# A change to a kernel

A Trainium2 kernel in raw Bass. Each change is traced through the code before it is run; then its result is given, and at the end why.

## The inputs

From the reference program:

~~~python
D_MODEL = 1024
BATCH = 1
SEQ = 512
DEPTH = 1
DEC_BATCH = 8
DEC_SEQ = 16
PAST_LEN = 256
CHUNK = 64
EPS = 1e-6
ROPE_BASE = 10000.0
RET_HEADS = 8
RET_DK = 64
RET_DV = 64
MLA_HEADS = 8
MLA_NOPE = 64
MLA_ROPE = 32
MLA_V = 64
MLA_Q_RANK = 256
MLA_KV_RANK = 256
Q_BLOCK = 128
RET_QK_W = RET_HEADS * RET_DK
RET_V_W = RET_HEADS * RET_DV
MLA_OUT_W = MLA_HEADS * MLA_V
MIX_W = RET_V_W + MLA_OUT_W
IN_COLS = 2 * RET_QK_W + 2 * RET_V_W + MLA_Q_RANK + MLA_KV_RANK + MLA_ROPE
PEER_HEADS = 8
PEER_N_KEYS = 128
PEER_N_EXPERTS = PEER_N_KEYS * PEER_N_KEYS
PEER_DK = 256
PEER_TOPK = 16
PEER_BLOCK = 256
kernel_name = 'hybrid_retention_mla_peer_stream'
_drawn_inputs = setup_inputs
def setup_inputs(seed: int = 0) -> dict:
    key = jax.random.key(seed)
    ks = jax.random.split(key, 20)
    f32 = jnp.float32
    def nrm(k, shape, scale):
        return jax.random.normal(k, shape, f32) * scale
    def gain(k, shape):
        return 1.0 + 0.02 * jax.random.normal(k, shape, f32)
    return {
        'x_prompt': nrm(ks[0], (BATCH, SEQ, D_MODEL), 1.0),
        'x_sample': nrm(ks[1], (DEC_BATCH, DEC_SEQ, D_MODEL), 1.0),
        'cache_mla_ckv': nrm(ks[2], (DEPTH, DEC_BATCH, PAST_LEN, MLA_KV_RANK), 1.0),
        'cache_mla_krope': nrm(ks[3], (DEPTH, DEC_BATCH, PAST_LEN, MLA_ROPE), 1.0),
        'state_retention': nrm(ks[4], (DEPTH, DEC_BATCH, RET_HEADS, RET_DK, RET_DV), 0.5),
        'ln1_w': gain(ks[5], (DEPTH, D_MODEL)),
        'w_in': nrm(ks[6], (DEPTH, D_MODEL, IN_COLS), D_MODEL ** -0.5),
        'ret_gn_w': gain(ks[7], (DEPTH, RET_V_W)),
        'mla_q_norm_w': gain(ks[8], (DEPTH, MLA_Q_RANK)),
        'mla_w_uq': nrm(ks[9], (DEPTH, MLA_Q_RANK, MLA_HEADS, MLA_NOPE + MLA_ROPE), MLA_Q_RANK ** -0.5),
        'mla_kv_norm_w': gain(ks[10], (DEPTH, MLA_KV_RANK)),
        'mla_w_uk': nrm(ks[11], (DEPTH, MLA_KV_RANK, MLA_HEADS, MLA_NOPE), MLA_KV_RANK ** -0.5),
        'mla_w_uv': nrm(ks[12], (DEPTH, MLA_KV_RANK, MLA_HEADS, MLA_V), MLA_KV_RANK ** -0.5),
        'w_o': nrm(ks[13], (DEPTH, MIX_W, D_MODEL), MIX_W ** -0.5),
        'ln2_w': gain(ks[14], (DEPTH, D_MODEL)),
        'peer_w_q': nrm(ks[15], (DEPTH, D_MODEL, PEER_HEADS * PEER_DK), D_MODEL ** -0.5),
        'peer_sub_keys': nrm(ks[16], (DEPTH, PEER_HEADS, 2, PEER_N_KEYS, PEER_DK // 2), (PEER_DK // 2) ** -0.5),
        'peer_u': nrm(ks[17], (DEPTH, PEER_N_EXPERTS, D_MODEL), D_MODEL ** -0.5),
        'peer_v': nrm(ks[18], (DEPTH, PEER_N_EXPERTS, D_MODEL), PEER_HEADS ** -0.5),
        'lnf_w': gain(ks[19], (D_MODEL,)),
    }
def setup_inputs(seed=0):
    import zlib
    import numpy as np
    out = dict(_drawn_inputs(seed))
    spreads = {}
    factors = {'ret_gn_w': 13.089,
     'mla_q_norm_w': 7.588,
     'mla_kv_norm_w': 2.736,
     'lnf_w': 22.76,
     'ln2_w': 13.378}
    for name, (base, spread) in spreads.items():
        noise = np.random.default_rng([zlib.crc32(name.encode()), seed]).standard_normal(out[name].shape)
        drawn = base * np.exp(spread * noise) if base else spread * noise
        out[name] = jnp.asarray(drawn.astype(out[name].dtype))
    for name, factor in factors.items():
        out[name] = (out[name] * factor).astype(out[name].dtype)
    return out
~~~

## The kernel

This version passes the check below. Parts that the changes do not touch are left out, as marked.

~~~python
from contextlib import ExitStack
import numpy as np
import concourse.bass as bass
from concourse import mybir
F32 = mybir.dt.float32
U32 = mybir.dt.uint32
ALU = mybir.AluOpType
ACT = mybir.ActivationFunctionType
AX_X = mybir.AxisListType.X
P = 128
D_MODEL = 1024
SEQ = 512
# ... lines 13 to 17 left out
HEADS = 8
HD = 64
ROPE = 32
RANK = 256
QD = HD + ROPE
IN_COLS = 4 * HEADS * HD + 2 * RANK + ROPE
PROMPT_TILES = SEQ // P
TILES = PROMPT_TILES + 1
SAMPLE = PROMPT_TILES
KD = D_MODEL // P
KEYS = 128
TOPK = 16
EXPERTS = KEYS * KEYS
HP = 2 * HEADS
PICKS = HEADS * TOPK
PARTS = 2
PART_PICKS = PICKS // PARTS
GROUP = 32
SHARE = P // GROUP
ITEMS = P // SHARE
NGROUPS = TILES * PICKS // GROUP
# ... lines 39 to 45 stand in the diff
OFF_CQ, OFF_CKV, OFF_KPE = 2048, 2304, 2560
MASKED = -1e30
LOWEST = -3.0e38
def boundary(t):
    checks = [("keys", 2, 7), ("keys", 3, 7), ("turn_idx", 0, 2), ("pairs", 1, 3), ("best", 2, 6), ("best", 3, 6),
# ... lines 51 to 54 left out
    out = []
    for i, check in enumerate(checks):
# ... lines 57 to 65 stand in the diff
            + [("ret_norm", 0, 11), ("silu", 0, 14), ("stats", 0, 2), ("latents", 0, 4)]
            + [("turn_c", 0, 3), ("q_rope", 0, 4), ("q_nope", 0, 6), ("q_lat", 0, 6), ("q_lat", 1, 4)]
            + [("attend", i, attend) for i in range(HEADS + 3)]
            + [("values_up", 0, 11), ("turn_mix", 0, 4)]
            + [("w_o", i, 6) for i in range(4)]
            + [("residual", 0, 5), ("norm2", 0, 4), ("turn_x2", 0, 5)]
            + [("query", i, 7) for i in range(6)] + [("query", 6, 9), ("query", 7, 9), ("query", 8, 15)] + boundary(t))
DOTS = 2
UNITS = PICKS // DOTS
# ... lines 75 to 81 stand in the diff
    if t == 0:
        return [EARLY.count((step, i)) for step, i, _ in steps_of(t)]
    shares = [share for _, _, share in steps_of(t)]
    total = ENDS[t] - ENDS[t - 1]
    upto = [round(total * sum(shares[:i]) / sum(shares)) for i in range(len(shares) + 1)]
    return [after - before for before, after in zip(upto, upto[1:])]
def unit_span(t, step):
    before = (0, *ENDS)[t] + sum(slot_units(t)[:step])
# ... lines 90 to 92 left out
def group_at(number, later):
    g, at = divmod(number - later, GROUP_UNITS)
    return g - 1 if at == 0 and 1 <= g <= NGROUPS else None
# ... lines 96 to 135 left out
def build(nc, a, out):
    g_sample = [float(np.exp(v * DEC_SEQ)) for v in log_decay()]
    ctx = ExitStack()
    with ctx:
        def sb(name, shape, dt=F32):
            return ctx.enter_context(nc.sbuf_tensor(name, shape, dt))
        def sem(name):
            return ctx.enter_context(nc.semaphore(name))
# ... lines 144 to 146 left out
        WB = 3
        wblk = sb("wblk", [P, WB, D_MODEL])
        PJ, MIX, R = 0, 3072, 4096
# ... lines 150 to 166 left out
        ident = sb("ident", [P, P])
        ln1 = sb("ln1", [P, KD])
        ln2 = sb("ln2", [P, D_MODEL])
        lnf = sb("lnf", [P, D_MODEL])
# ... lines 171 to 175 left out
        ckvt = keys_all[:, 1024:2048].rearrange("p (k n) -> p k n", k=2)
        krt = keys_all[0:ROPE, 2048:2560]
# ... lines 178 to 184 stand in the diff
        pair_idx = sb("pair_idx", [P, 2, PICKS], U32)
        dots = sb("dots", [P, 2, GROUP])
        wgt = sb("wgt", [P, SHARE, GROUP])
        ssq1 = sb("ssq1", [P, TILES])
        rstd1 = sb("rstd1", [P, TILES])
        stat = sb("stat", [P, 64])
# ... lines 191 to 200 left out
        xt_pair = three(wv(R, 2 * D_MODEL), KD)
        stage = three(wv(R + 2 * D_MODEL, 2 * 512), 2)
# ... lines 203 to 205 left out
        pj = wv(PJ, IN_COLS)
# ... lines 207 to 250 left out
        bj = three(wv(MIX + 896, 128).bitcast(U32), HEADS)
        sm = [wv(R + 6144 + PART_PICKS * i, PART_PICKS) for i in range(8)]
# ... lines 253 to 259 stand in the diff
            return F[i][0:parts, :].rearrange("p (k n) -> p k n", k=8)
        xt_in, xs_in, consts_in, small_in = (sem("xt0_in"), sem("xt_pair_in")), (sem("xs0_in"), sem("xs_in")), (sem("consts0_in"), sem("consts_in")), sem("small_in")
# ... lines 262 to 273 left out
        xt_ok, mm_in, ev_in = sem("xt_ok"), sem("mm_in"), sem("ev_in")
        xt_pair_ok, ev_pj = sem("xt_pair_ok"), sem("ev_pj")
# ... lines 276 to 287 left out
        tr_p, ev_pt, mm_pv, ev_pv = sem("tr_p"), sem("ev_pt"), sem("mm_pv"), sem("ev_pv")
# ... lines 289 to 291 left out
        ms_2, root_2, x2_ok, tr_x2, ev_x2 = sem("ms_2"), sem("root_2"), sem("x2_ok"), sem("tr_x2"), sem("ev_x2")
        ev_pq, mm_ps, ev_ps = sem("ev_pq"), sem("mm_ps"), sem("ev_ps")
# ... lines 294 to 306 stand in the diff
        def pieces(t):
            return [(P * j, min(P, nkeys(t) - P * j)) for j in range((nkeys(t) + P - 1) // P)]
        block = ctx.enter_context(nc.Block())
        @block.sync
        def _(sp):
# ... lines 312 to 322 left out
            sp.wait_ge(mm_in, NIN)
# ... lines 324 to 338 left out
            for t in range(TILES):
                if t == SAMPLE:
                    sp.wait_ge(state_ok, SAMPLE)
# ... lines 342 to 358 left out
                sp.dma_start(hbuf[:, t % 2, :], a["x_all"][P * t:P * t + P, :]).then_inc(xres_in, 16)
                if t - 1 in PAIRED:
                    for i in range(2):
                        sp.wait_ge(stored[i], 48 * (t // 2 + 1))
                    sp.dma_start(pj, proj_d[t // 2]).then_inc(pj_in, 16)
                if t == SAMPLE - 1:
                    sp.wait_ge(ev_s, 2 * SAMPLE)
                    sp.dma_start(dmask[:, :, :], a["d_sample"]).then_inc(dmask_in, 16)
                if t == SAMPLE:
                    sp.wait_ge(new_ckv_out, 16)
                    for b in range(DEC_BATCH + 2):
                        if b < DEC_BATCH:
                            if b >= 2:
                                sp.wait_ge(mm_sc, SAMPLE * HEADS + b - 1)
# ... lines 373 to 375 left out
                        if b >= 2:
                            c = b - 2
                            if c >= 2:
                                sp.wait_ge(mm_pv, SAMPLE * HEADS + c - 1)
# ... lines 380 to 384 left out
                for i in range(KD + HP):
# ... lines 386 to 388 left out
                    src = a["w_o"][P * i:P * i + P, :] if i < KD else a["w_q"][i - KD]
                    sp.dma_start(wblk[:, n % WB, :], src).then_inc(wblk_in[n % WB], 16)
                    if t == SAMPLE - 1 and i == KD + 4:
                        sp.wait_ge(ev_pv, SAMPLE * HEADS)
                        sp.wait_ge(outs_done, 32 * SAMPLE)
                        for h in range(ST_BUFS):
                            sp.dma_start(st_buf[h], a["state"][h]).then_inc(st_landed[h], 16)
                if t in PAIRED:
                    for b in range(IN_BLOCKS):
                        n = block_base(t) + KD + HP + b
                        sp.wait_ge(wblk_used, n - WB + 1)
                        if b < IN_BLOCKS - 1:
                            dst, src = wblk[:, n % WB, :], a["w_in"][b // 4, :, D_MODEL * (b % 4):D_MODEL * (b % 4 + 1)]
                        else:
                            dst, src = wblk[:, n % WB, 0:KD * ROPE], a["w_in_pe"]
                        sp.dma_start(dst, src).then_inc(wblk_in[n % WB], 16)
                        if b == 1:
                            sp.wait_ge(mm_ps, 4 * (t + 1))
                            sp.dma_start(xt_pair, a["x_t"][:, :, P * (t + 1):P * (t + 3)]).then_inc(xt_in[1], 16)
# ... lines 408 to 412 left out
            sp.wait_ge(outs_done, 16 * (1 + SAMPLE + TILES))
# ... lines 414 to 416 left out
        def _(pool):
            for cb, buf in loads:
                if cb in (3, 4):
                    pool.wait_ge(mm_in, cb - 2)
                src = a["w_in"][cb] if cb < 5 else a["w_in_pe"]
                pool.dma_start(win[buf].rearrange("p k n -> p (k n)"), src).then_inc(win_in[buf], 16)
            nc.gpsimd.memset(spread_w[:, :, :], 0.0).then_inc(spread_zero, 1)
            pool.wait_ge(mm_in, NIN)
            pool.wait_ge(sq_done, TILES)
            def wait_slot(place):
                if place >= SLOTS:
                    table, n = slot_user[place - SLOTS]
                    if table == "u":
                        pool.wait_ge(dot_ok, n + 1)
                    else:
                        pool.wait_ge(rows_done, n + 1)
            def gather_u(n):
# ... lines 434 to 437 left out
                nc.gpsimd.indirect_dma_start(row_slot[u_place(n) % SLOTS], None, a["u"],
                                             bass.IndirectOffsetOnAxis(eidx[:, t % 2, pick:pick + 1], 0)
                                             ).then_inc(row_in[u_place(n) % SLOTS], 16)
            def gather_v(n):
                t, item = divmod(n, PICKS)
                if item % PART_PICKS == 0:
                    pool.wait_ge(idx_ok, SHARE * (n // PART_PICKS + 1))
                wait_slot(v_place(n))
                nc.gpsimd.indirect_dma_start(row_slot[v_place(n) % SLOTS], None, a["v"],
                                             bass.IndirectOffsetOnAxis(pair_idx[:, t % 2, item:item + 1], 0)
                                             ).then_inc(row_in[v_place(n) % SLOTS], 16)
# ... lines 449 to 454 left out
        def _(pe):
            mm, tr = nc.tensor.matmul, nc.tensor.transpose
            def project_first(cb, buf):
                pe.wait_ge(win_in[buf], 16 * (1 + (cb in (3, 4))))
                pe.wait_ge(xt_ok, KD)
                if cb >= 4:
                    pe.wait_ge(ev_in, cb - 3)
# ... lines 462 to 465 left out
            for cb, buf in loads:
                project_first(cb, buf)
            pe.wait_ge(consts_in[0], 16 * 5)
            def project(t, b):
                p, cb = t // 2, b // 4
# ... lines 471 to 491 stand in the diff
                    dst = f4(g, HD)
                    for i in range(4):
                        last = tr(dst[:, i, :], qk[:, HD * (4 * g + i):HD * (4 * g + i + 1)], ident[:, :])
# ... lines 495 to 502 left out
            def ret_sums(t):
# ... lines 504 to 511 left out
                if t < SAMPLE:
                    if t >= 1:
                        pe.wait_ge(state_ok, t)
                        for h in range(HEADS):
                            last = mm(f8(3)[:, h, :], q_t[:, h, :], state[:, h, :], start=True, stop=True)
                        last.then_inc(mm_os, 1)
                    for h in range(HEADS):
                        last = mm(f8(0, HD)[:, h, :], kdec[:, HD * h:HD * h + HD], v[:, HD * h:HD * h + HD],
# ... lines 520 to 525 stand in the diff
                mm(F[h % 2][:, :], q_t[:, h, :], st_buf[h % ST_BUFS], start=True, stop=True).then_inc(mm_ss, 1)
                if h >= 1:
                    pe.wait_ge(ev_su, h)
                pe.wait_ge(vm_ok, h + 1)
                mm(F[3][0:HD, :], kdec[:, HD * h:HD * h + HD], vmask[h % 2].rearrange("p b e -> p (b e)"),
                   start=True, stop=True).then_inc(mm_su, 1)
            w4 = w_uq[:, :, :].rearrange("p k (h d) -> p k h d", h=HEADS)
            def turn_c(t):
# ... lines 534 to 538 left out
                for k in range(2):
                    tr(f4(2)[:, k, :], cqn[:, P * k:P * k + P], ident[:, :])
                    tr(f4(2)[:, 2 + k, :], kv_new[:, P * k:P * k + P], ident[:, :])
                tr(F[3][0:ROPE, 0:P], kpe, ident[:, :]).then_inc(tr_c, 1)
            def q_rope(t):
                pe.wait_ge(ev_c, t + 1)
                for k in range(2):
# ... lines 546 to 551 stand in the diff
                        last = mm(f4(1)[half, h // 2, :], w4[:, k, h, 0:HD], cq_t[:, k, :], start=(k == 0), stop=(k == 1))
                last.then_inc(mm_qn, 1)
            def q_lat(t, k):
# ... lines 555 to 593 left out
            def turn_probs(t, u):
# ... lines 595 to 598 left out
                for j, (lo, w) in enumerate(pieces(t)):
                    last = tr(F[2][0:w, P * j:P * j + P], prob[u % 2][:, lo:lo + w], ident[:, :])
                last.then_inc(tr_p, 1)
            def values(t, u):
                n = t * HEADS + u
                pe.wait_ge(ev_pt, n + 1)
                if t == SAMPLE:
                    pe.wait_ge(values_in[u % 2], 32 * (u // 2 + 1))
                if u >= 1:
                    pe.wait_ge(ev_pv, n)
                for k in range(2):
                    for j, (lo, w) in enumerate(pieces(t)):
                        if t < SAMPLE:
                            lhs = ckv[:, j, P * k:P * k + P]
                        else:
                            lhs = ca[u % 2][:, j, P * k:P * k + P] if j < 2 else ca_n[u % 2][:, P * k:P * k + P]
                        last = mm(F[3][:, P * k:P * k + P], lhs, prob_t[u % 2][0:w, P * j:P * j + P],
                                  start=(j == 0), stop=(j == len(pieces(t)) - 1))
                last.then_inc(mm_pv, 1)
            def values_up(t):
                pe.wait_ge(ev_pv, HEADS * (t + 1))
# ... lines 620 to 624 left out
            def turn_mix(t):
                pe.wait_ge(y_ok, t + 1)
                for g in range(2):
                    if g == 1:
                        pe.wait_ge(ev_mo, t + 1)
                    for i in range(4):
                        k = 4 * g + i
                        last = tr(f4(1 + g)[:, i, :], mix[:, P * k:P * k + P], ident[:, :])
                    last.then_inc(tr_mix, 1)
# ... lines 634 to 639 stand in the diff
                    for half, bank in ((0, 3), (1, 0)):
                        last = mm(F[bank][:, :], mix_t[:, k, :], wblk[:, n % WB, 512 * half:512 * half + 512],
                                  start=(k == 0), stop=(k == KD - 1), skip_group_check=True)
# ... lines 643 to 652 stand in the diff
                    pe.wait_ge(ev_x2, 2 * (t + 1))
                g = i // 2
                bank = 3 if g % 2 == 0 else 0
                if g >= 2 and i % 2 == 0:
                    pe.wait_ge(ev_pq, 4 * t + g - 1)
                for hp in (2 * i, 2 * i + 1):
                    n = block_base(t) + KD + hp
                    pe.wait_ge(wblk_in[n % WB], 16 * (n // WB + 1))
                    for k in range(KD):
                        last = mm(f4(bank)[:, hp % 4, :], wblk[:, n % WB, P * k:P * k + P], x2_t[:, k, :],
                                  start=(k == 0), stop=(k == KD - 1))
                    last.then_inc(wblk_used, 1)
            def key_scores(t, g):
# ... lines 666 to 671 stand in the diff
                    hp = 4 * g + i
                    last = mm(f4(1 + g % 2)[:, i, :], pq_t[:, hp, :], subk[:, hp, :], start=True, stop=True)
# ... lines 674 to 690 stand in the diff
                    pe.wait_ge(y_done, t)
                else:
                    pe.wait_ge(ev_in, NIN)
                for c in range(2):
                    last = mm(acc[:, 512 * c:512 * c + 512], ident[:, :], hbuf[:, t % 2, 512 * c:512 * c + 512],
                              start=True, stop=False, skip_group_check=True)
                last.then_inc(sum_ok, 1)
            def add_row(q):
# ... lines 699 to 701 left out
                if i == 0:
                    pe.wait_ge(spread_ok, g + 1)
                pe.wait_ge(row_in[v_place(q) % SLOTS], 16 * (v_place(q) // SLOTS + 1))
                at = 256 * (i % 4) + ROPE * (i // 4)
                for c in range(2):
                    last = mm(acc[ROPE * (i % 4):ROPE * (i % 4) + ROPE, 512 * c:512 * c + 512],
                              spread_w[:, g % 2, at:at + ROPE], row_slot[v_place(q) % SLOTS][:, 512 * c:512 * c + 512],
# ... lines 709 to 715 stand in the diff
            def run_units(t, step):
                for number in unit_span(t, step):
                    unit(number)
            for t in range(TILES):
                for number, (step, i, _) in enumerate(steps_of(t)):
# ... lines 721 to 749 left out
                    elif step == "turn_x2":
                        turn_x2(t)
                    elif step == "query":
                        if i < HEADS:
                            query(t, i)
                        if i >= 2 and i % 2 == 0:
                            key_scores(t, i // 2 - 1)
                    elif step == "project":
# ... lines 758 to 763 stand in the diff
        @block.scalar
        def _(act):
# ... lines 766 to 777 left out
            for cb in range(NIN):
                act.wait_ge(mm_in, cb + 1)
                nc.scalar.activation(pj[:, 512 * cb:512 * cb + width[cb]], banks[cb % 4][:, 0:width[cb]], ACT.Copy,
                                     scale=rstd1[:, 0:1]).then_inc(ev_in, 1)
            def scale_pair(t):
                act.wait_ge(xt_in[1], 16 * (t // 2 + 1))
                for k in range(KD):
                    nc.scalar.activation(xt_pair[:, k, :], xt_pair[:, k, :], ACT.Copy, scale=ln1[:, k:k + 1]
                                         ).then_inc(xt_pair_ok, 1)
            def project(t, cb):
                p, w = t // 2, width[cb]
# ... lines 789 to 799 stand in the diff
                              ).then_inc(stored[cb % 2], 16)
            def turn_qk(t):
# ... lines 802 to 804 left out
                for g in range(4):
                    act.wait_ge(tr_qk, 4 * t + g + 1)
                    dst = (q_t, q_t, k_t, k_t)[g][:, 4 * (g % 2):4 * (g % 2) + 4, :]
                    copy(dst, f4(g, HD)).then_inc(ev_qk, 1)
                nc.scalar.activation(sgm, pj[:, OFF_G:OFF_G + 512], ACT.Exp, scale=-1.0).then_inc(eg_ok, 1)
# ... lines 810 to 814 left out
            def turn_c(t):
# ... lines 816 to 819 left out
                copy(rt, F[3][0:ROPE, 0:P]).then_inc(ev_c, 1)
            def q_nope(t):
                act.wait_ge(mm_qn, t + 1)
                copy(qn_t, f4(1)).then_inc(ev_qn, 1)
            def q_lat(t, k):
                if k == 0:
                    for g, bank in ((0, 3), (1, 0)):
                        act.wait_ge(tr_pe, 2 * t + g + 1)
                        spread_copy(t, qpe_t, slice(4 * g, 4 * g + 4), f4(bank, ROPE)).then_inc(ev_pe, 1)
                for g in range(2):
                    bank = ((1, 2), (3, 0))[k][g]
                    act.wait_ge(mm_ql, 4 * t + 2 * k + g + 1)
                    spread_copy(t, qlat[:, k, :, :], slice(g, HEADS, 2), f4(bank)).then_inc(ev_ql, 1)
            def exps(t, u):
# ... lines 834 to 838 left out
                nc.scalar.activation(prob[u % 2][:, 0:nk], F[u % 2][:, 0:nk], ACT.Exp, scale=SCALE,
                                     bias=stat[:, 24 + u % 2:25 + u % 2],
                                     accum_out=stat[:, 26 + u % 2:27 + u % 2]).then_inc(exp_ok, 1)
# ... lines 842 to 851 left out
            def copy_values(t, u):
                act.wait_ge(mm_pv, t * HEADS + u + 1)
                src = F[3][:, 0:256].rearrange("p (k n) -> p k n", k=2)
                if t < SAMPLE:
                    copy(olat[:, :, u, :], src).then_inc(ev_pv, 1)
                else:
# ... lines 858 to 860 left out
                    last.then_inc(ev_pv, 1)
            def values_up(t):
                act.wait_ge(mm_mo, t + 1)
                copy(mix[:, 512:1024], F[0][:, :]).then_inc(ev_mo, 1)
            def turn_mix(t):
                for g in range(2):
                    act.wait_ge(tr_mix, 2 * t + g + 1)
                    copy(mix_t[:, 4 * g:4 * g + 4, :], f4(1 + g)).then_inc(ev_mix, 1)
            def turn_x2(t):
                for g in range(2):
                    act.wait_ge(tr_x2, 2 * t + g + 1)
                    copy(x2_t[:, 4 * g:4 * g + 4, :], f4(1 + g)).then_inc(ev_x2, 1)
            def copy_queries(t, g):
# ... lines 874 to 876 left out
                copy(pq_t[:, 4 * g:4 * g + 4, :], f4(3 if g % 2 == 0 else 0)).then_inc(ev_pq, 1)
            def copy_key_scores(t, g):
                act.wait_ge(mm_ps, 4 * t + g + 1)
                copy(sc[:, 4 * g:4 * g + 4, :], f4(1 + g % 2)).then_inc(ev_ps, 1)
            def exp_gates(t, part):
                act.wait_ge(bd_ok, PARTS * t + part + 1)
                nc.scalar.activation(sm[1], sm[0], ACT.Exp).then_inc(be_ok, 1)
            def gelu(g):
                act.wait_ge(dot_ok, GROUP * (g + 1))
                nc.scalar.activation(dots[:, g % 2, :], dots[:, g % 2, :], ACT.Gelu).then_inc(gel_ok, 1)
            def fill(g):
                act.wait_ge(tr_w, g + 1)
                if g < 2:
                    act.wait_ge(spread_zero, 1)
                else:
# ... lines 892 to 898 stand in the diff
            def finish(t):
                act.wait_ge(rows_done, PICKS * (t + 1))
                if t >= 1:
                    act.wait_ge(y_out, 16 * t)
                nc.scalar.activation(ybuf[:, :], acc[:, :], ACT.Square, accum_out=stat[:, 36:37]).then_inc(sq_f, 1)
                act.wait_ge(ms_f, t + 1)
                nc.scalar.activation(stat[:, 38:39], stat[:, 37:38], ACT.Sqrt).then_inc(root_f, 1)
# ... lines 906 to 912 stand in the diff
            def run_units(t, step):
                for number in unit_span(t, step):
                    unit(number)
            for t in range(TILES):
                for number, (step, i, _) in enumerate(steps_of(t)):
                    if step == "turn_qk":
                        turn_qk(t)
                    elif step == "silu":
                        act.wait_ge(ms_gn, t + 1)
                        nc.scalar.activation(stat[:, 8:16], stat[:, 0:8], ACT.Sqrt).then_inc(root_gn, 1)
                    elif step == "latents":
                        act.wait_ge(ms_c, t + 1)
                        nc.scalar.activation(stat[:, 18:20], stat[:, 16:18], ACT.Sqrt).then_inc(root_c, 1)
# ... lines 926 to 942 left out
                    elif step == "norm2":
                        act.wait_ge(ms_2, t + 1)
                        nc.scalar.activation(stat[:, 31:32], stat[:, 30:31], ACT.Sqrt).then_inc(root_2, 1)
# ... lines 946 to 958 left out
                    elif step == "project":
                        if i % 4 == 3 or i == IN_BLOCKS - 1:
# ... lines 961 to 966 stand in the diff
        @block.vector
        def _(dve):
            v = nc.vector
            steps = [0]
            def link(ins):
                steps[0] += 1
                ins.then_inc(dve_step, 1)
                dve.wait_ge(dve_step, steps[0])
# ... lines 975 to 990 left out
            for k in range(KD):
                v.tensor_scalar(xt[:, k, :], xt[:, k, :], ln1[:, k:k + 1], None, ALU.mult).then_inc(xt_ok, 1)
# ... lines 993 to 1001 left out
            def rotate_qk(t):
                if t == 0:
                    dve.wait_ge(ev_in, NIN)
                elif t - 1 in PAIRED:
                    dve.wait_ge(picks_ok, PARTS * t)
                    dve.wait_ge(ev_pj, 12 * (t // 2 + 1))
                else:
                    dve.wait_ge(picks_ok, PARTS * t)
# ... lines 1010 to 1016 left out
            def ret_scores(t):
                if t == SAMPLE:
                    dve.wait_ge(dmask_in, 16)
                for g in range(2):
                    dve.wait_ge(mm_s, 2 * t + g + 1)
                    v.tensor_tensor(s_td[g], f4(g), dmask[:, 4 * g:4 * g + 4, :], ALU.mult).then_inc(ev_s, 1)
            def sample_state(h):
# ... lines 1024 to 1029 left out
                v.tensor_tensor(ost[0], f8(h % 2), row(q_sample[:, h, :], HD), ALU.mult).then_inc(ev_ss, 1)
# ... lines 1031 to 1033 left out
                v.scalar_tensor_tensor(st_buf[h % ST_BUFS], st_buf[h % ST_BUFS], g_sample[h], F[3][0:HD, :],
                                       ALU.mult, ALU.add).then_inc(ev_su, 1)
            def ret_norm(t):
# ... lines 1037 to 1039 left out
                else:
# ... lines 1041 to 1049 left out
                    else:
                        link(v.tensor_tensor(state[:, :, :], state[:, :, :], row(s_decay[:, :], HD), ALU.mult))
                        v.tensor_tensor(state[:, :, :], state[:, :, :], f8(0, HD), ALU.add).then_inc(state_ok, 1)
# ... lines 1053 to 1058 left out
                v.tensor_scalar(var, var, 1.0 / HD, EPS, ALU.mult, ALU.add).then_inc(ms_gn, 1)
            def silu(t):
# ... lines 1061 to 1070 left out
                v.tensor_tensor(mix[:, 0:512], ret_o, sgm, ALU.mult).then_inc(y_ok, 1)
# ... lines 1072 to 1080 left out
            def latents(t):
# ... lines 1082 to 1086 left out
                v.scalar_tensor_tensor(kv, pj[:, OFF_CKV:OFF_CKV + RANK], stat[:, 19:20], kvw[:, :],
                                       ALU.mult, ALU.mult).then_inc(c_ok, 1)
                rotate(kpe, pj[:, OFF_KPE:OFF_KPE + ROPE], ktmp, cos32[:, t, :], sin32[:, t, :], 1, ROPE // 2
                       ).then_inc(kpe_ok, 1)
            def maxima(t, u):
# ... lines 1092 to 1099 left out
                v.tensor_scalar(stat[:, 24 + u % 2:25 + u % 2], stat[:, 20 + u % 2:21 + u % 2], -SCALE, None,
                                ALU.mult).then_inc(nm_ok, 1)
            def normalise(t, u):
# ... lines 1103 to 1105 left out
                link(v.reciprocal(stat[:, 28 + u % 2:29 + u % 2], stat[:, 26 + u % 2:27 + u % 2]))
                v.tensor_scalar(prob[u % 2][:, 0:nk], prob[u % 2][:, 0:nk], stat[:, 28 + u % 2:29 + u % 2], None,
                                ALU.mult).then_inc(p_ok, 1)
            def residual(t):
                h = hbuf[:, t % 2, :]
                dve.wait_ge(wblk_used, block_base(t) + KD)
# ... lines 1112 to 1118 stand in the diff
                if t == 0:
# ... lines 1120 to 1126 stand in the diff
                    last = v.max(vals[:, i, 0:8], values_of(i))
                link(last)
# ... lines 1129 to 1149 left out
            def places(t, part):
# ... lines 1151 to 1153 left out
                place = bj[:, heads].rearrange("p h k -> p (h k)")
# ... lines 1155 to 1163 left out
            def gates(t, part):
# ... lines 1165 to 1169 left out
                dve.wait_ge(be_ok, PARTS * t + part + 1)
                link(v.tensor_reduce(stat[:, 48:48 + PART], three(sm[1], PART), AX_X, ALU.add))
                link(v.reciprocal(stat[:, 48:48 + PART], stat[:, 48:48 + PART]))
                v.tensor_tensor(three(gate[:, t % 2, cols], PART), three(sm[1], PART), row(stat[:, 48:48 + PART], TOPK),
                                ALU.mult).then_inc(picks_ok, 1)
            def key_top16(t, g):
                dve.wait_ge(ev_ps, 4 * t + g + 1)
                top16(range(4 * g, 4 * g + 4), lambda i: sc[:, i, :], tv, ti)
            def best(i):
                top16(range(2 * i, 2 * i + 2), lambda i: candf[:, i % PART, :], bv, bj)
            def turn_idx(t, part):
# ... lines 1181 to 1187 stand in the diff
            def weigh(g):
                t, at = divmod(g, PICKS // GROUP)
                cols = slice(GROUP * at, GROUP * at + GROUP)
                dve.wait_ge(gel_ok, g + 1)
                if g >= 1:
# ... lines 1193 to 1206 stand in the diff
                v.tensor_scalar(stat[:, 37:38], stat[:, 36:37], 1.0 / D_MODEL, EPS, ALU.mult, ALU.add
                                ).then_inc(ms_f, 1)
                dve.wait_ge(root_f, t + 1)
                link(v.reciprocal(stat[:, 39:40], stat[:, 38:39]))
                v.scalar_tensor_tensor(ybuf[:, :], acc[:, :], stat[:, 39:40], lnf[:, :],
                                       ALU.mult, ALU.mult).then_inc(y_done, 1)
# ... lines 1213 to 1285 left out
def kernel(**inputs):
# ... lines 1287 to 1295 left out
    arrays.update(
# ... lines 1297 to 1302 left out
        ln2=spread(x["ln2_w"][0]), lnf=spread(x["lnf_w"]),
# ... lines 1304 to 1307 left out
        w_o=con(x["w_o"][0]),
# ... lines 1309 to 1334 left out
~~~

## The check

Each version is built for the chip and then run in the instruction-level simulator with its race detector on. The run must end, and the outputs must be finite and agree with the reference within bounds. A version can fail by a data race, a semaphore race, a deadlock, NaN or inf, wrong values, a read of memory that it has not written, or a refusal by the build. The simulator fills memory that was never written with NaN and refuses most reads of bytes that still belong to an earlier tile.

## Change 1, to the kernel above

~~~diff
--- before.py
+++ after.py
@@ -39,7 +39,7 @@
 PAIRED = (0, 2)
 IN_BLOCKS = 21
 ST_BUFS = 5
-SLOTS = 15
+SLOTS = 16
 LAG = 16
 SCALE = float(QD) ** -0.5
 OFF_Q, OFF_K, OFF_V, OFF_G = 0, 512, 1024, 1536
@@ -57,9 +57,21 @@
         out.append(check)
         out += [("project", b, 4) for b in range(cuts[i], cuts[i + 1])]
     return out + [("turn_idx", 1, 2)] + [("project", b, 7) for b in range(cuts[-1], IN_BLOCKS)]
+WEIGHED_AT = {1: {("ret_sums", 0): 0, ("attend", 5): 1, ("best", 2): 2},
+              2: {("ret_sums", 0): 3, ("attend", 9): 4, ("query", 1): 5, ("project", 8): 6},
+              3: {("ret_sums", 0): 7, ("attend", 6): 8, ("w_o", 3): 9, ("best", 2): 10},
+              4: {("ret_sums", 0): 11, ("attend", 4): 12, ("w_o", 3): 13, ("best", 2): 14}}
+FIRST_LEFT = 15
 def block_base(t):
     return t * (KD + HP) + IN_BLOCKS * sum(s < t for s in PAIRED)
 def steps_of(t):
+    out = []
+    for step, i, share in stages_of(t):
+        out.append((step, i, share))
+        if (step, i) in WEIGHED_AT.get(t, {}):
+            out.append(("weigh", WEIGHED_AT[t][(step, i)], 1))
+    return out
+def stages_of(t):
     attend = (4, 5, 6, 8, 7)[t]
     states = [("state", i, 5) for i in range(HEADS)] if t == SAMPLE else []
     return ([("rotate", 0, 9), ("turn_qk", 0, 6), ("ret_scores", 0, 6), ("ret_sums", 0, 8)] + states
@@ -75,7 +87,7 @@
 GROUP_UNITS = GROUP // DOTS
 V_AFTER = GROUP_UNITS + LAG // DOTS
 ALL_UNITS = UNITS * TILES + V_AFTER
-ENDS = (17, 58, 122, 186, 250)
+ENDS = (17, 62, 128, 190, 254)
 EARLY = ((("pairs", 1), ("best", 3), ("places", 1), ("gates", 1))
          + tuple(("project", b) for b in range(IN_BLOCKS - 9, IN_BLOCKS)) + (("project", 14), ("project", 16), ("project", 18), ("project", 20)))
 def slot_units(t):
@@ -178,7 +190,7 @@
         st_buf = [keys_all[0:HD, 512 * i:512 * i + 512] for i in range(ST_BUFS)]
         state = sb("state", [HD, HEADS, HD])
         hbuf = sb("hbuf", [P, 2, D_MODEL])
-        xn2 = sb("xn2", [P, 2, D_MODEL])
+        xn2 = sb("xn2", [P, D_MODEL])
         ybuf = sb("ybuf", [P, D_MODEL])
         eidx = sb("eidx", [P, 2, PICKS], U32)
         gate = sb("gate", [P, 2, PICKS])
@@ -253,7 +265,16 @@
         eidx_f = [wv(R + 6656 + 256 * i, 256) for i in range(PARTS)]
         F = [ctx.enter_context(nc.psum_tensor(f"F{i}", [P, 512], F32)) for i in range(4)]
         acc = ctx.enter_context(nc.psum_tensor("acc", [P, D_MODEL], F32))
-        W = [ctx.enter_context(nc.psum_tensor(f"W{i}", [P, 512], F32)) for i in range(2)]
+        xps = ctx.enter_context(nc.psum_tensor("xps", [P, D_MODEL], F32))
+        def weigh_bank(g):
+            if g >= FIRST_LEFT:
+                return F[0][:, P * (g % 2):P * (g % 2) + P]
+            t, place = next((t, place) for t in WEIGHED_AT for place in WEIGHED_AT[t] if WEIGHED_AT[t][place] == g)
+            if place[0] == "attend":
+                return F[3][:, 256:256 + P]
+            return F[{"ret_sums": 1, "w_o": 1, "query": 1, "best": 0, "project": 2}[place[0]]][:, 0:P]
+        def weighed(t, step):
+            return next((g + 1 for place, g in WEIGHED_AT.get(t, {}).items() if place[0] in step), None)
         def f4(i, parts=P):
             return F[i][0:parts, :].rearrange("p (k n) -> p k n", k=4)
         def f8(i, parts=P):
@@ -294,13 +315,13 @@
         bd_ok, be_ok, picks_ok = sem("bd_ok"), sem("be_ok"), sem("picks_ok")
         eidx_f_ok, tr_idx, idx_ok = sem("eidx_f_ok"), sem("tr_idx"), sem("idx_ok")
         row_in = [sem(f"row_in{i}") for i in range(SLOTS)]
-        dot_ok, rows_done = sem("dot_ok"), sem("rows_done")
+        xps_ok, dot_ok, rows_done = sem("xps_ok"), sem("dot_ok"), sem("rows_done")
         gel_ok, wgt_ok, tr_w, spread_zero, spread_ok = (sem("gel_ok"), sem("wgt_ok"), sem("tr_w"),
                                                         sem("spread_zero"), sem("spread_ok"))
         sq_f, ms_f, root_f, y_done = sem("sq_f"), sem("ms_f"), sem("root_f"), sem("y_done")
         loads = [(0, 0), (1, 1), (2, 2), (3, 0), (4, 1), (5, 3)]
         NIN = len(loads)
-        banks = [acc[:, 0:512], acc[:, 512:1024], W[0][:, :], W[1][:, :]]
+        banks = [acc[:, 0:512], acc[:, 512:1024], xps[:, 0:512], xps[:, 512:1024]]
         width = [512] * 5 + [ROPE]
         def nkeys(t):
             return P * (t + 1) if t < SAMPLE else PAST + DEC_SEQ
@@ -471,21 +492,23 @@
                 n = block_base(t) + KD + HP + b
                 if b == 0:
                     pe.wait_ge(xt_pair_ok, KD * (p + 1))
-                if b % 4 == 0:
-                    if cb < 2:
-                        pe.wait_ge(ev_ps, 4 * t + 3 + cb)
-                    else:
-                        pe.wait_ge(ev_pj, 12 * p + 2 * (cb - 1))
+                    pe.wait_ge(ev_ps, 4 * (t + 1))
+                elif b % 4 == 0:
+                    pe.wait_ge(ev_pj, 12 * p + 2 * cb)
                 pe.wait_ge(wblk_in[n % WB], 16 * (n // WB + 1))
                 ks = range(2 * (b % 4), 2 * (b % 4) + 2) if cb < 5 else range(KD)
                 for i, k in enumerate(ks):
                     for tile in range(2):
-                        last = mm(F[2 * (cb % 2) + tile][:, 0:width[cb]], xt_pair[:, k, P * tile:P * tile + P],
+                        last = mm(F[tile][:, 0:width[cb]], xt_pair[:, k, P * tile:P * tile + P],
                                   wblk[:, n % WB, width[cb] * i:width[cb] * i + width[cb]],
                                   start=(k == 0), stop=(k == KD - 1), skip_group_check=True)
                 last.then_inc(wblk_used, 1)
             def turn_qk(t):
                 pe.wait_ge(qk_ok, t + 1)
+                if t >= 1:
+                    pe.wait_ge(idx_ok, SHARE * PARTS * t)
+                if t >= 2:
+                    pe.wait_ge(spread_ok, weighed(t - 1, ("best", "project")))
                 if t - 1 in PAIRED:
                     pe.wait_ge(ev_pj, 12 * (t // 2 + 1))
                 for g in range(4):
@@ -520,6 +543,8 @@
                                   start=True, stop=True)
                     last.then_inc(mm_up, 1)
             def sample_state(h):
+                if h == 1:
+                    pe.wait_ge(spread_ok, weighed(SAMPLE, ("ret_sums",)))
                 if h >= 2:
                     pe.wait_ge(ev_ss, h - 1)
                 pe.wait_ge(st_landed[h % ST_BUFS], 16 * (h // ST_BUFS + 1))
@@ -546,6 +571,8 @@
                     last = mm(F[0][:, 0:256], cq_t[:, k, :], w4[:, k, :, HD:QD], start=(k == 0), stop=(k == 1))
                 last.then_inc(mm_pe, 1)
             def q_nope(t):
+                if t >= 1:
+                    pe.wait_ge(spread_ok, weighed(t, ("ret_sums",)))
                 for h in range(HEADS):
                     half = slice(HD * (h % 2), HD * (h % 2) + HD)
                     for k in range(2):
@@ -634,6 +661,8 @@
             def w_o(t, i):
                 if i == 0:
                     pe.wait_ge(ev_mix, 2 * (t + 1))
+                    if t >= 1:
+                        pe.wait_ge(spread_ok, weighed(t, ("attend",)))
                 for k in (2 * i, 2 * i + 1):
                     n = block_base(t) + k
                     pe.wait_ge(wblk_in[n % WB], 16 * (n // WB + 1))
@@ -643,10 +672,12 @@
                     last.then_inc(wblk_used, 1)
             def turn_x2(t):
                 pe.wait_ge(x2_ok, t + 1)
+                if weighed(t, ("w_o",)):
+                    pe.wait_ge(spread_ok, weighed(t, ("w_o",)))
                 for g in range(2):
                     for i in range(4):
                         k = 4 * g + i
-                        last = tr(f4(1 + g)[:, i, :], xn2[:, t % 2, P * k:P * k + P], ident[:, :])
+                        last = tr(f4(1 + g)[:, i, :], xn2[:, P * k:P * k + P], ident[:, :])
                     last.then_inc(tr_x2, 1)
             def query(t, i):
                 if i == 0:
@@ -666,6 +697,8 @@
                 if t == 0 and g == 0:
                     pe.wait_ge(gains_in, 16 * 3)
                 pe.wait_ge(ev_pq, 4 * t + g + 1)
+                if g == 0 and weighed(t, ("query",)):
+                    pe.wait_ge(spread_ok, weighed(t, ("query",)))
                 if g >= 2:
                     pe.wait_ge(ev_ps, 4 * t + g - 1)
                 for i in range(4):
@@ -674,17 +707,15 @@
                 last.then_inc(mm_ps, 1)
             def turn_idx(t, part):
                 pe.wait_ge(eidx_f_ok, PARTS * t + part + 1)
-                if t >= 1:
-                    pe.wait_ge(idx_ok, SHARE * (PARTS * (t - 1) + part + 1))
                 for g in range(2):
-                    last = tr(W[1][:, 256 * part + P * g:256 * part + P * g + P], eidx_f[part][:, P * g:P * g + P],
+                    last = tr(F[3][:, 256 * part + P * g:256 * part + P * g + P], eidx_f[part][:, P * g:P * g + P],
                               ident[:, :])
                 last.then_inc(tr_idx, 1)
             def weigh(g):
                 pe.wait_ge(wgt_ok, g + 1)
-                if g >= 2:
+                if g > FIRST_LEFT:
                     pe.wait_ge(spread_ok, g - 1)
-                tr(W[0][:, P * (g % 2):P * (g % 2) + P], wgt[:, :, :].rearrange("p q k -> p (q k)"), ident[:, :]
+                tr(weigh_bank(g), wgt[:, :, :].rearrange("p q k -> p (q k)"), ident[:, :]
                    ).then_inc(tr_w, 1)
             def first_sum(t):
                 if t >= 1:
@@ -709,7 +740,7 @@
                               start=False, stop=False, skip_group_check=True)
                 last.then_inc(rows_done, 1)
             def unit(number):
-                if group_at(number, 6) is not None:
+                if group_at(number, 6) is not None and group_at(number, 6) >= FIRST_LEFT:
                     weigh(group_at(number, 6))
                 for n in rows_at(number):
                     add_row(n)
@@ -758,6 +789,8 @@
                         project(t, i)
                     elif step == "turn_idx":
                         turn_idx(t, i)
+                    elif step == "weigh":
+                        weigh(i)
                     run_units(t, number)
             for number in units_left():
                 unit(number)
@@ -789,11 +822,11 @@
                 act.wait_ge(wblk_used, block_base(t) + KD + HP + min(4 * cb + 4, IN_BLOCKS))
                 if t == 0 and cb == 0:
                     act.wait_ge(rstd1_ok, 2)
-                nc.scalar.activation(pj[:, 512 * cb:512 * cb + w], F[2 * (cb % 2)][:, 0:w], ACT.Copy,
+                nc.scalar.activation(pj[:, 512 * cb:512 * cb + w], F[0][:, 0:w], ACT.Copy,
                                      scale=rstd1[:, t + 1:t + 2]).then_inc(ev_pj, 1)
                 if 3 * p + cb // 2 > 0:
                     act.wait_ge(stored[cb % 2], 16 * (3 * p + cb // 2))
-                nc.scalar.activation(stage[:, cb % 2, 0:w], F[2 * (cb % 2) + 1][:, 0:w], ACT.Copy,
+                nc.scalar.activation(stage[:, cb % 2, 0:w], F[1][:, 0:w], ACT.Copy,
                                      scale=rstd1[:, t + 2:t + 3]).then_inc(ev_pj, 1)
                 act.wait_ge(ev_pj, 12 * p + 2 * cb + 2)
                 act.dma_start(proj_d[p, :, 512 * cb:512 * cb + w], stage[:, cb % 2, 0:w]
@@ -892,7 +925,7 @@
                     act.wait_ge(rows_done, ITEMS * (g - 1))
                 for q in range(SHARE):
                     part = slice(GROUP * q, GROUP * q + GROUP)
-                    src = W[0][part, P * (g % 2):P * (g % 2) + P].rearrange("p (j x) -> p j x", j=4)[:, :, q:ROPE:SHARE]
+                    src = weigh_bank(g)[part, :].rearrange("p (j x) -> p j x", j=4)[:, :, q:ROPE:SHARE]
                     dst = spread_w[part, g % 2, :].rearrange("p (j x) -> p j x", j=4)[:, :, q:256:ROPE + SHARE]
                     last = copy(dst, src)
                 last.then_inc(spread_ok, 1)
@@ -906,7 +939,7 @@
             def unit(number):
                 if group_at(number, 0) is not None:
                     gelu(group_at(number, 0))
-                if group_at(number, 6) is not None:
+                if group_at(number, 6) is not None and group_at(number, 6) >= FIRST_LEFT:
                     fill(group_at(number, 6))
                 if finish_at(number) is not None:
                     finish(finish_at(number))
@@ -961,6 +994,8 @@
                             project(t, i // 4)
                     elif step == "picks":
                         exp_gates(t, i)
+                    elif step == "weigh":
+                        fill(i)
                     run_units(t, number)
             for number in units_left():
                 unit(number)
@@ -1112,7 +1147,7 @@
                 dve.wait_ge(xres_in, 16 * (t + 1))
                 v.tensor_tensor(h[:, 0:512], h[:, 0:512], F[3][:, :], ALU.add)
                 link(v.tensor_tensor(h[:, 512:1024], h[:, 512:1024], F[0][:, :], ALU.add))
-                link(v.tensor_tensor_reduce(xn2[:, t % 2, :], h, h, 1.0, 0.0, ALU.mult, ALU.add, stat[:, 30:31]))
+                link(v.tensor_tensor_reduce(xn2[:, :], h, h, 1.0, 0.0, ALU.mult, ALU.add, stat[:, 30:31]))
                 v.tensor_scalar(stat[:, 30:31], stat[:, 30:31], 1.0 / D_MODEL, EPS, ALU.mult, ALU.add
                                 ).then_inc(ms_2, 1)
             def norm2(t):
@@ -1120,7 +1155,7 @@
                     dve.wait_ge(gains_in, 16 * 3)
                 dve.wait_ge(root_2, t + 1)
                 link(v.reciprocal(stat[:, 31:32], stat[:, 31:32]))
-                v.scalar_tensor_tensor(xn2[:, t % 2, :], hbuf[:, t % 2, :], stat[:, 31:32], ln2[:, :],
+                v.scalar_tensor_tensor(xn2[:, :], hbuf[:, t % 2, :], stat[:, 31:32], ln2[:, :],
                                        ALU.mult, ALU.mult).then_inc(x2_ok, 1)
             def top16(span, values_of, vals, idx):
                 for i in span:
@@ -1181,7 +1216,7 @@
                 dve.wait_ge(tr_idx, PARTS * t + part + 1)
                 for q in range(SHARE):
                     held = slice(GROUP * q, GROUP * q + GROUP)
-                    src = W[1][held, 256 * part:256 * part + 256].rearrange("p (g j x) -> p g j x", g=2, j=4)
+                    src = F[3][held, 256 * part:256 * part + 256].rearrange("p (g j x) -> p g j x", g=2, j=4)
                     dst = pair_idx[held, t % 2, PART_PICKS * part:PART_PICKS * part + PART_PICKS]
                     v.tensor_copy(dst.rearrange("p (g m j) -> p g j m", g=2, j=4), src[:, :, :, q:ROPE:SHARE]
                                   ).then_inc(idx_ok, 1)
@@ -1193,14 +1228,21 @@
                     dve.wait_ge(tr_w, g)
                 v.tensor_tensor(wgt[:, :, :], mid(dots[:, g % 2, :], SHARE), mid(gate[:, t % 2, cols], SHARE), ALU.mult
                                 ).then_inc(wgt_ok, 1)
+            def first_dot(t):
+                if t >= 1:
+                    dve.wait_ge(dot_ok, PICKS * t)
+                else:
+                    dve.wait_ge(ev_in, NIN)
+                v.tensor_copy(xps[:, :], xn2[:, :]).then_inc(xps_ok, 1)
+                dve.wait_ge(xps_ok, t + 1)
             def dot(n):
                 g, k = divmod(n, GROUP)
                 if n % PICKS == 0:
-                    dve.wait_ge(x2_ok, n // PICKS + 1)
+                    first_dot(n // PICKS)
                 at = u_place(n)
                 dve.wait_ge(row_in[at % SLOTS], 16 * (at // SLOTS + 1))
                 v.tensor_tensor_reduce(row_slot[at % SLOTS], row_slot[at % SLOTS],
-                                       xn2[:, n // PICKS % 2, :], 1.0, 0.0, ALU.mult, ALU.add,
+                                       xps[:, :], 1.0, 0.0, ALU.mult, ALU.add,
                                        dots[:, g % 2, k:k + 1]).then_inc(dot_ok, 1)
             def finish(t):
                 dve.wait_ge(sq_f, t + 1)
~~~

### Trace

1. Hunks in order.
 - `SLOTS` 15→16: one more row slot and one more `row_in` semaphore.
 - `WEIGHED_AT`, `FIRST_LEFT`, `steps_of`/`stages_of`: groups 0–14 are weighed at named steps, each adding a step of share 1.
 - `ENDS`: new unit boundaries.
 - `xn2`: two halves become one.
 - `xps` (2 PSUM banks) replaces `W`; `weigh_bank` and `weighed` are added.
 - `xps_ok` is added; `banks` uses `xps`.
 - PE: `project` uses only F[0]/F[1]; new `spread_ok`/`idx_ok` waits in `turn_qk`, `sample_state`, `q_nope`, `w_o`, `turn_x2`, `key_scores`; `turn_idx` moves to F[3]; `weigh` uses `weigh_bank`; units weigh only g >= 15.
 - ACT: `project` reads F[0]/F[1]; `fill` reads `weigh_bank`, with the same split between steps and units.
 - DVE: `xn2` unindexed, `turn_idx` reads F[3], `first_dot` copies `xn2` to `xps`, `dot` reads `xps`.

2. Space. A row slot holds 1024 fp32, so it adds 4096 bytes per partition if `row_slot` is sized by `SLOTS`; `xn2` drops 4096. Net zero. PSUM: F 4 banks, `acc` 2, `xps` 2, total 8, which is all there is. Semaphores rise by two (`row_in15`, `xps_ok`); the full count is in omitted lines.

3. Operands. `v.tensor_copy(xps[:, :], xn2[:, :])` writes fp32 to PSUM from VectorE, which is legal. `dot` reads one SBUF and one PSUM tensor. The Trainium skill's PSUM page allows VectorE one PSUM tensor input, so this closes.

4. Is `xn2` read before it is written, now that `dot` no longer waits on `x2_ok`? DVE's `norm2` increments `x2_ok`; PE's `turn_x2` waits for it, then `ev_x2`, the query matmuls, `ev_pq`, `mm_ps` and `ev_ps` follow. DVE waits `ev_ps` in `key_top16` before picks of the tile exist. The chain orders the copy after the write.

5. Is the single `xn2` overwritten too soon? A tile has 64 units. Tile 1's first dot is unit 64, inside tile 2's span 62..127, third unit, before `residual(2)`. Tile 2's is unit 128, first of tile 3. Tile 3's is 192, in tile 4's 190..253, third unit. Tile 4's is 256, among the units left. Each copy precedes the next `residual`, and `dve.wait_ge(xps_ok, t + 1)` orders it. Reuse of `xps` waits `dot_ok >= PICKS * t`; for t=0, `ev_in >= NIN` frees the `banks` use. Closed.

6. `project` with two banks: block 0 waits `ev_ps >= 4 * (t + 1)`; cb=1 waits `ev_pj >= 12p + 2`, cb=5 waits 12p+10. Both evacuations of the previous cb count 2, so the F[0]/F[1] reuse is ordered.

7. `turn_idx` in F[3]: the last query use of bank 3 is g=2, read by ACT under `ev_pq`; `key_scores(t, 2)` waits for `ev_pq >= 4t+3` on PE before it. The next tile's `turn_qk` waits `idx_ok >= SHARE * PARTS * t`. Closed.

8. Positions of the weigh steps. Does each fall after the group's gelu and before its rows? ACT's unit runs `gelu(group_at(number, 0))`: `divmod(32, 16)` gives gelu(1) at unit 32, so gelu(g) is at unit 16(g+1). `V_AFTER` = 16 + 8 = 24 and `ALL_UNITS` = 320 + 24, so rows of group g begin at unit 24 + 16g; the body of `rows_at` is omitted, but 640 rows at two a unit end exactly at unit 343. The old `group_at(number, 6)` put the weigh at 22 + 16g, two units earlier, which agrees. `add_row` waits `spread_ok >= g + 1` at a group's first row.

9. Tile 1 by hand. Units 17..61, total 45. Let S be the sum of shares; part of `boundary` is omitted, so S is kept as an unknown. `upto` before a step is round(45 × shares so far / S).
 - `rotate`..`ret_sums`: 9+6+6+8 = 29. Weigh 0 follows; for S between 300 and 340 four units have run, 17..20. gelu(0) was unit 16, rows at 24. This closes for gelu and rows.
 - Weigh share 1 → 30; `ret_norm`..`latents` 31 → 61; `turn_c`..`q_lat` 23 → 84; `attend` 0..5 at 5 each → 114. Weigh 1 stands here.
 - Then 1 + 25 → 140; `values_up`, `turn_mix` 15 → 155; `w_o` 24 → 179; `residual`, `norm2`, `turn_x2` 14 → 193; `query` 42+9+9+15 → 268; `keys` 14, `turn_idx` 2, `pairs` 3, `best 2` 6 → 293. Weigh 2 stands here.

10. Weigh 1 requirement. ACT's `fill(1)` waits `tr_w >= 2`, which needs PE's `weigh(1)`, `wgt_ok >= 2`, and DVE's wait `gel_ok >= 2`. That increment is ACT's own gelu at unit 32, so ACT must have run 16 units (17..32) first: 45 × 114 / S >= 15.5, hence S <= 330.9. Otherwise ACT stands in `fill(1)` ahead of the gelu that releases it.

11. Weigh 2 requirement. Rows of group 2 begin at unit 56, where PE waits `spread_ok >= 3`. That comes from `fill(2)` after PE's own `weigh(2)`, so at most 39 units (17..55) may precede it: 45 × 293 / S <= 39.5, hence S >= 333.8. Otherwise PE stands at unit 56 ahead of its own `weigh(2)`.

12. Can an S satisfy both? No: S <= 330.9 and S >= 333.8 exclude each other. S = 330 gives 5130/330 = 15.5 → 16, fine, and 13185/330 = 39.95 → 40, so unit 56 is ahead of weigh 2. S = 334 gives 15.36 → 15 for weigh 1, so unit 32 comes after `fill(1)`; weigh 2 gets 39.48 → 39. S = 332 fails both. The unknown tail of `boundary` therefore does not rescue tile 1, unless an omitted line reorders the checks ahead of `best 2`. The margin is a few shares, so such a line would matter.

13. Other tiles. In tile 2, 66 units, weigh 5 stands after 218 shares and needs gelu(5), unit 96, done: 35 units, S <= 417. In tile 4, 64 units, weigh 14 stands after 356 shares; rows of group 14 are at unit 248, so at most 58 units and S >= 389.5. With 365 known shares in tile 4 counting the final `turn_idx`, the omitted checks must sum to at least 25. Tile 2 has at least 398 known shares (21 projects at 4 or more), plus 25 gives 423, and 66 × 218 / 423 = 34.0. If both boundaries use the same checks, these disagree as well, pointing the same way.

14. Ranking. Buffers, banks and `xps` reuse close where lines are printed. The fixed positions in `WEIGHED_AT` do not: in tile 1 either ACT waits in `fill(1)` for its own later gelu, or PE waits at unit 56 for its own later `weigh(2)`. Both are waits within an in-order queue, on every schedule. The forecast is a deadlock; the doubt lies in the omitted tail of `boundary` and in `rows_at`.

Verdict before the run: it deadlocks (chance of passing: 27 in 100).

### Result

The version failed with a data race.

~~~text
PsumBankConflict: PSUM bank conflict (core 0): Activation READ(F3) and the earlier PE WRITE(F3) both use PSUM bank 3, partitions 0-31, and nothing orders them: the earlier instruction is PE instruction #655 and engine Activation is only synchronized with PE instructions through #648.
Prior Instruction I-6521 :  PE Matmult out=[dt.float32@F3_set+128:[[512, 128], [1, 128]]] in=[dt.float32@work_set+10560:[[12992, 128], [1, 128]], dt.float32@keys_all_set+384:[[2560, 128], [1, 128]]] start_tensor_calc=False stop_tensor_calc=True tile_size=(128, 128) tile_position=(0, 0)  update:S[mm_pv]++1
Current Instruction I-10673 : ACT TensorCopy wait:S[spread_zero]>=1 out=[dt.float32@spread_w_set+1024:[[2048, 32], [256, 4], [36, 8]]] in=[dt.float32@F3_set+256:[[512, 32], [4, 32]]] 
~~~

## Trying a fix

The current instruction is the ACT copy in `fill(1)`: it writes `spread_w` at 1024 and reads F3 from column 256. The prior one is PE #655, the last `values` matmul, to F3 column 128 with `mm_pv`. `fill(1)` waited for `tr_w >= 2`, so ACT knows PE through #648, and #655 comes after the transpose. `values` waits for `ev_pt` and `ev_pv`, never for `spread_ok`. The fault is `weigh_bank` placing the attend groups in F3: disjoint columns still share a bank. The `w_o` wait is too late. A repair can hold the next `values` for that `spread_ok`. The mirror slip: `weigh` can write F3 while ACT copies the last `values`, so it needs their `ev_pv`. The printed writers of the other weighing banks wait for their reader.

~~~diff
--- before.py
+++ after.py
@@ -627,6 +627,10 @@
                     last = tr(F[2][0:w, P * j:P * j + P], prob[u % 2][:, lo:lo + w], ident[:, :])
                 last.then_inc(tr_p, 1)
+            bank3 = [0, 0]
             def values(t, u):
                 n = t * HEADS + u
+                if bank3[1]:
+                    pe.wait_ge(spread_ok, bank3[1])
+                bank3[:] = [n + 1, 0]
                 pe.wait_ge(ev_pt, n + 1)
                 if t == SAMPLE:
@@ -714,4 +718,7 @@
             def weigh(g):
                 pe.wait_ge(wgt_ok, g + 1)
+                if g + 1 in [weighed(t, ("attend",)) for t in WEIGHED_AT]:
+                    pe.wait_ge(ev_pv, bank3[0])
+                    bank3[1] = g + 1
                 if g > FIRST_LEFT:
                     pe.wait_ge(spread_ok, g - 1)
~~~

F3 now passes from the copied values to the transpose and from the finished fill to the next `values`. The `ev_pv` wait is safe if ACT copies the last values before its fill; #655 had passed such a wait, so that order is likely in every tile. No space or semaphore is added. The larger risk is the deadlock of trace steps 11 and 13: `fill(1)` got its gelu, but weigh 2 may still stand behind unit 56. Chance of passing: 50 in 100.

The patched version deadlocked.

~~~text
DeadlockException: Deadlock detected!
simulate(): machine quiescent with 17 timeline(s) still parked — deadlock:
  core 0 I-10750: parked on SemWait { wait: SyncWait { sync_type: semaphore, id: 232, ant_name: Some("tr_w"), wait_mode: sem_ge_imm, wait_value: Some(3), wait_reg: None }, receive_overhead_ns: 4 }
  core 0 I-12343: parked on SemWait { wait: SyncWait { sync_type: semaphore, id: 209, ant_name: Some("tr_idx"), wait_mode: sem_ge_imm, wait_value: Some(3), wait_reg: None }, receive_overhead_ns: 7 }
  core 0 I-12344: parked on DeviceAcquire { device: Engine { engine: DVE, component: WAIT_STAGE }, role: OTHER, parts: DeviceParts { mask: 65535, mode: 0 } }
  core 0 I-12345: parked on DeviceAcquire { device: Engine { engine: DVE, component: WAIT_STAGE }, role: OTHER, parts: DeviceParts { mask: 65535, mode: 0 } }
[cut]
~~~

### A second try, on top of the first

The race is gone, and the deadlock it hid shows. ACT waits for `tr_w >= 3` in `fill(2)`, DVE for `tr_idx >= 3`; the list is cut before PE. PE likely stands at unit 56, where `add_row(64)` needs `spread_ok >= 3`, ahead of both its `turn_idx(1, 0)` and its own weigh 2: trace step 11. Being ahead of `turn_idx` means 45 x 282 / S rounds to 40, so S <= 321 in tile 1. The same tail makes weighs 10 and 14 late and, likely, 8 and 12; weigh 5 is likely early. Group g needs unit 16g+16 before it and unit 16g+24 after it. `query` 7, `query` 6, `attend` 4 and `attend` 2 meet this. F3 is free once `key_scores(t, 2)` has waited for `ev_pq`; `turn_idx` must then wait for the fill.

~~~diff
--- before.py
+++ after.py
@@ -58,8 +58,8 @@
         out += [("project", b, 4) for b in range(cuts[i], cuts[i + 1])]
     return out + [("turn_idx", 1, 2)] + [("project", b, 7) for b in range(cuts[-1], IN_BLOCKS)]
-WEIGHED_AT = {1: {("ret_sums", 0): 0, ("attend", 5): 1, ("best", 2): 2},
-              2: {("ret_sums", 0): 3, ("attend", 9): 4, ("query", 1): 5, ("project", 8): 6},
-              3: {("ret_sums", 0): 7, ("attend", 6): 8, ("w_o", 3): 9, ("best", 2): 10},
-              4: {("ret_sums", 0): 11, ("attend", 4): 12, ("w_o", 3): 13, ("best", 2): 14}}
+WEIGHED_AT = {1: {("ret_sums", 0): 0, ("attend", 5): 1, ("query", 7): 2},
+              2: {("ret_sums", 0): 3, ("attend", 9): 4, ("query", 6): 5, ("project", 8): 6},
+              3: {("ret_sums", 0): 7, ("attend", 4): 8, ("w_o", 3): 9, ("query", 7): 10},
+              4: {("ret_sums", 0): 11, ("attend", 2): 12, ("w_o", 3): 13, ("query", 7): 14}}
 FIRST_LEFT = 15
 def block_base(t):
@@ -271,7 +271,7 @@
                 return F[0][:, P * (g % 2):P * (g % 2) + P]
             t, place = next((t, place) for t in WEIGHED_AT for place in WEIGHED_AT[t] if WEIGHED_AT[t][place] == g)
-            if place[0] == "attend":
+            if place[0] in ("attend", "query"):
                 return F[3][:, 256:256 + P]
-            return F[{"ret_sums": 1, "w_o": 1, "query": 1, "best": 0, "project": 2}[place[0]]][:, 0:P]
+            return F[{"ret_sums": 1, "w_o": 1, "project": 2}[place[0]]][:, 0:P]
         def weighed(t, step):
             return next((g + 1 for place, g in WEIGHED_AT.get(t, {}).items() if place[0] in step), None)
@@ -508,6 +508,6 @@
                 if t >= 1:
                     pe.wait_ge(idx_ok, SHARE * PARTS * t)
-                if t >= 2:
-                    pe.wait_ge(spread_ok, weighed(t - 1, ("best", "project")))
+                if weighed(t - 1, ("project",)):
+                    pe.wait_ge(spread_ok, weighed(t - 1, ("project",)))
                 if t - 1 in PAIRED:
                     pe.wait_ge(ev_pj, 12 * (t // 2 + 1))
@@ -702,6 +702,4 @@
                     pe.wait_ge(gains_in, 16 * 3)
                 pe.wait_ge(ev_pq, 4 * t + g + 1)
-                if g == 0 and weighed(t, ("query",)):
-                    pe.wait_ge(spread_ok, weighed(t, ("query",)))
                 if g >= 2:
                     pe.wait_ge(ev_ps, 4 * t + g - 1)
@@ -712,4 +710,6 @@
             def turn_idx(t, part):
                 pe.wait_ge(eidx_f_ok, PARTS * t + part + 1)
+                if weighed(t, ("query",)):
+                    pe.wait_ge(spread_ok, weighed(t, ("query",)))
                 for g in range(2):
                     last = tr(F[3][:, 256 * part + P * g:256 * part + P * g + P], eidx_f[part][:, P * g:P * g + P],
~~~

With S at 304 to 321 in tile 1, weigh 2 stands after 35 to 37 units, inside the allowed 32 to 39; weighs 5, 8, 10, 12 and 14 fall inside their windows by the same count. The moved groups share F3 with `turn_idx`, which now waits for their fill. Space and semaphores stay. The remaining risks are weigh 6, whose place among the omitted cuts is uncounted, and the unprinted order of ACT's query copies and DVE's weighing. Chance of passing: 60 in 100.

The patched version passed the check.

The pass confirms that the added waits and the moved weighs close the race and the deadlock in the check; the patched version was not run on a chip. It holds the next `values` for the `fill` of an attend group, and it moves six of the fixed positions: those of groups 2, 5, 8, 10, 12 and 14. The repeat of the `turn_idx` wait at part 1 adds nothing. The `ev_pv` wait and each move were not tested alone. The unit counts rest on left-out lines of `boundary`, so S and the place of PE stay likely.

## Why change 1 failed

The deciding rule is the Trainium skill's PSUM page: two engines in one bank × 32-partition quadrant at once collide, even at disjoint columns. If the two overlap on a chip, the error `PSUM_COLLISION` is raised and the colliding read mostly returns wrong data. In the passing kernel `weigh` wrote `W[0]`, a bank that `values` never touched.

The second fault follows from program order: a wait cannot be met by an instruction that stands later in the waiting engine's own queue.

The trace in hindsight. No step visited bank 3 during attend. Step 14 said "Buffers, banks and `xps` reuse close where lines are printed", but step 7 had tested F[3] only around `turn_idx`. Eight heads of values run over `HEADS + 3` steps, so some must follow `("attend", 5)`. The new wait in `w_o` comes only after all of them.

Steps 10 to 12 asked which of two hangs would come. ACT reached the copy in `fill(1)`, behind its `tr_w` wait, so step 10's hang did not happen. The first try's deadlock fits step 11's, though the place of PE is inferred. The forecast of a deadlock was thus sound for a second fault, and the ranking was wrong because the race stands earlier in tile 1.

If S is at most 321 in tile 1, the left-out shares sum to at most 19, since 302 are known. Step 13 asked for at least 25 in tile 4, so group 14 would have hung too if tile 4 has the same left-out checks. In the patched version weigh 1 after 114 shares and weigh 2 after 253 ask only that S lie between about 289 and 330, so step 12's exclusion is gone.

To carry over. When a transpose and its evacuation move into a PSUM bank that other code uses, check that the next access to the same 32-partition quadrants of that bank by another engine is ordered after the evacuation, and the transpose after the bank's earlier reader, by a wait or a chain of waits, whatever the columns.
